# Two-layer token mixer with RWKV recurrence, sparse, latent and memory attention

A Trainium2 kernel in raw Bass, and a series of changes to it. Each change is traced through the code, then its result is given.

The kernel traces its operations into five engine queues, `pe`, `act`, `dve`, `pool` and `sp`; each operation carries tokens, that is semaphore and value pairs, which `emit` turns into `wait_ge` calls. Operations traced under the stream `""` go straight to `q.ops`, while those traced under a named stream are held until `interleave` merges the streams by a simple time model, placing an operation only after the producers of its tokens. Buffers carry `ready` and `free` tokens and PSUM banks `free` tokens, and `Stack.close` adds a barrier on every semaphore before SBUF is used again. Phase A projects the normalized input, phase 2 runs the recurrence (`pre`, `seq`) and the top-k attention (`index`, `attend`) as four merged streams, and `mix_out` multiplies by an output weight, adds the residual and normalizes over 16 tiles of 128 rows. `phase45` computes the second layer's attention, and `phase6` runs `mix_out` again to write the output.

## The inputs

The reference program's inputs, by name, type and shape:

~~~text
x: float32 [1, 2048, 1024]
norm_g: float32 [1, 1024]
w_in: float32 [1, 1024, 3076]
mu_shift: float32 [1, 1600]
w0: float32 [1, 512]
w_up: float32 [1, 32, 512]
a0: float32 [1, 512]
a_up: float32 [1, 32, 512]
k_k: float32 [1, 8, 64]
k_a: float32 [1, 8, 64]
r_k: float32 [1, 8, 64]
gn_g: float32 [1, 8, 64]
gn_b: float32 [1, 8, 64]
q_norm_g: float32 [1, 256]
kv_norm_g: float32 [1, 128]
w_uq: float32 [1, 256, 512]
w_uk: float32 [1, 8, 128, 64]
w_uv: float32 [1, 8, 128, 64]
w_qidx: float32 [1, 256, 256]
kidx_g: float32 [1, 64]
kidx_b: float32 [1, 64]
w_out: float32 [1, 1024, 1024]
final_g: float32 [1024]
mem_2: float32 [1, 256, 1024]
positions_2: int32 [1, 2048]
norm_g_l0_2: float32 [1024]
w_in_l0_2: float32 [1024, 1952]
q_norm_g_l0_2: float32 [384]
kv_norm_g_l0_2: float32 [256]
w_uq_l0_2: float32 [384, 1152]
w_ukv_l0_2: float32 [256, 1536]
mem_norm_g_l0_2: float32 [1024]
w_mem_kv_l0_2: float32 [1024, 512]
w_out_l0_2: float32 [1024, 1024]
norm_g_l1_2: float32 [1024]
w_in_l1_2: float32 [1024, 2048]
w_fnet_l1_2: float32 [4, 192, 192]
mem_norm_g_l1_2: float32 [1024]
w_mem_kv_l1_2: float32 [1024, 512]
w_out_l1_2: float32 [1024, 1024]
final_norm_g_2: float32 [1024]
~~~

## The kernel

This version passes the check below. Parts that the changes do not touch are left out, as marked.

~~~python
import math
from contextlib import ExitStack
import numpy as np
import concourse.bass as bass
from concourse import mybir
F32 = mybir.dt.float32
BF16 = mybir.dt.bfloat16
I32 = mybir.dt.int32
ALU = mybir.AluOpType
ACT = mybir.ActivationFunctionType
AX = mybir.AxisListType.X
T = 2048
D = 1024
NT = T // 128
C = 64
UT = 256
NC = UT // C
TOPK = 256
NEG = -3.0e38
BIAS = -1.0e30
DECAY = math.exp(-0.5)
K_ID, K_BLK, K_ONE, K_GM, K_LV, K_RS, K_SEL, K_NEG = 0, 128, 256, 384, 512, 1280, 1536, 1600
K_INV, K_PH, K_SGN, K_N = 1616, 1617, 1618, 1619
V_G1 = 0
V_MU = 8
V_MUL = 20
V_W0, V_A0, V_KK, V_KA, V_RK, V_GG, V_GB = 21, 25, 29, 33, 37, 41, 45
V_QN, V_KVN, V_IG, V_IB = 49, 51, 52, 53
V_G2, V_QN2, V_KVN2, V_GM = 54, 62, 65, 67
V_N = 75
def flat(toks):
    out = []
    for t in toks:
        if isinstance(t, list):
            out += flat(t)
        elif t is not None:
            out.append(t)
    return out
class Op:
    def __init__(self, fns, toks, sem, inc, value, cost, lag):
        self.fns, self.toks, self.sem, self.inc, self.value = fns, toks, sem, inc, value
        self.cost, self.lag = cost, lag
class Queue:
    def __init__(self, name, sem, cost=0.3):
        self.name, self.make, self.cost = name, sem, cost
        self.sems, self.count, self.held, self.ops, self.pending, self.stream = {}, {}, {}, [], {}, ""
    @property
    def sem(self):
        if self.stream not in self.sems:
            self.sems[self.stream] = self.make(f"s_{self.name}{self.stream}")
        return self.sems[self.stream]
    @property
    def n(self):
        return self.count.get(self.stream, 0)
    def after(self, *toks):
        self.pending.setdefault(self.stream, []).extend(flat(toks))
    def put(self, fns, sem, inc, value, cost, lag=0.12):
        op = Op(fns, self.pending.pop(self.stream, []), sem, inc, value, cost, lag)
        (self.held.setdefault(self.stream, []) if self.stream else self.ops).append(op)
    def __call__(self, fn, *toks, cost=None):
        return self.several([fn], *toks, cost=cost)
    def several(self, fns, *toks, cost=None):
        self.after(*toks)
        v = self.count[self.stream] = self.n + 1
        self.put(fns, self.sem, 1, v, self.cost if cost is None else cost)
        return (self.sem, v)
    def emit(self, e):
        seen = {}
        def wait(toks):
            for sem, v in toks:
                if seen.get(sem.name, 0) < v:
                    seen[sem.name] = v
                    e.wait_ge(sem, v)
        for op in self.ops:
            wait(op.toks)
            for fn in op.fns:
                i = fn(e)
            i.then_inc(op.sem, op.inc)
        wait(self.pending.get("", []))
class Chan:
    def __init__(self, sem):
        self.sem, self.n = sem, 0
    def __call__(self, q, out, in_, *toks):
        q.after(*toks)
        if self.n:
            q.after((self.sem, self.n))
        self.n += 16
        q.put([lambda e: e.dma_start(out, in_)], self.sem, 16, self.n, 0.1, 2.5)
        return (self.sem, self.n)
def interleave(queues, streams):
    done = {}
    open_ = {(op.sem.name, op.value) for q in queues for s in streams for op in q.held.get(s, [])}
    place = {(q.name, s): 0 for q in queues for s in streams}
    clock = {q.name: 0.0 for q in queues}
    while True:
        best = None
        for q in queues:
            for s in streams:
                ops, at = q.held.get(s, []), place[(q.name, s)]
                if at == len(ops):
                    continue
                toks = [(t[0].name, t[1]) for t in ops[at].toks]
                toks = [t for t in toks if t in open_]
                if any(t not in done for t in toks):
                    continue
                start = max([clock[q.name]] + [done[t] for t in toks])
                if best is None or (start, at / len(ops)) < best[0]:
                    best = ((start, at / len(ops)), q, s, ops[at])
        if best is None:
            break
        (start, _), q, s, op = best
        place[(q.name, s)] += 1
        clock[q.name] = start + op.cost
        done[(op.sem.name, op.value)] = start + op.cost + op.lag
        op.toks = q.pending.pop("", []) + op.toks
        q.ops.append(op)
    for q in queues:
        for s in streams:
            assert place[(q.name, s)] == len(q.held.get(s, []))
            q.held.pop(s, None)
class Bank:
    def __init__(self, t):
        self.t, self.free = t, []
class Buf:
    def __init__(self, t):
        self.t, self.ready, self.free = t, [], []
def span(ap):
    n = 1
    for d in ap.shape[1:]:
        n *= d
    return n
def program(nc, A, upto=6):
    ctx = ExitStack()
    with ctx:
        def sem(n):
            return ctx.enter_context(nc.semaphore(n))
        pe, act, dve, pool, sp = queues = [Queue(n, sem) for n in ("pe", "act", "dve", "pool", "sp")]
        chans = {}
        def dma(name, q, out, in_, *toks):
            if name not in chans:
                chans[name] = Chan(sem("d_" + name))
            return chans[name](q, out, in_, *toks)
        def now():
            return [(m, q.count[k]) for q in queues for k, m in q.sems.items()] + [(c.sem, c.n) for c in chans.values()]
        def barrier():
            t = now()
            for q in queues:
                q.after(t)
        def stream(name):
            for q in queues:
                q.stream = name
        def flow(*names):
            stream("")
            interleave(queues, names)
        big = ctx.enter_context(nc.psum_tensor("psum", [128, 4096], F32))
        banks = [Bank(big[:, 512 * i:512 * i + 512]) for i in range(8)]
        def mms(items, *toks):
            fns = []
            for it in items:
                if len(it) == 3:
                    fns.append(lambda e, it=it: e.transpose(it[0], it[1], it[2]))
                else:
                    fns.append(lambda e, it=it: e.matmul(it[0], it[1], it[2], start=it[3], stop=it[4],
                                                         skip_group_check=True))
            cost = sum(span(it[0]) * (0.00167 if len(it) > 3 else 0.00084) for it in items)
            return pe.several(fns, *toks, cost=cost)
        def d_tt(o, a, b, op, *toks):
            return dve(lambda e: e.tensor_tensor(o, a, b, op), *toks, cost=0.08 + 0.00104 * span(o))
        def d_ts(o, a, s1, s2, op0, op1, *toks):
            if op1 is None:
                return dve(lambda e: e.tensor_scalar(o, a, s1, None, op0), *toks, cost=0.08 + 0.0007 * span(o))
            return dve(lambda e: e.tensor_scalar(o, a, s1, s2, op0, op1), *toks, cost=0.08 + 0.0007 * span(o))
        def d_stt(o, a, s, b, op0, op1, *toks):
            return dve(lambda e: e.scalar_tensor_tensor(out=o, in0=a, scalar=s, in1=b, op0=op0, op1=op1), *toks,
                       cost=0.08 + 0.00104 * span(o))
        def d_copy(o, a, *toks):
            return dve(lambda e: e.tensor_copy(o, a), *toks, cost=0.08 + 0.0008 * span(o))
        def p_tt(o, a, b, op, *toks):
            return pool(lambda e: e.tensor_tensor(o, a, b, op), *toks, cost=0.15 + 0.0015 * span(o))
        def a_act(o, a, f, *toks, bias=0.0, scale=1.0, acc=None):
            if acc is None:
                return act(lambda e: e.activation(o, a, f, bias=bias, scale=scale), *toks,
                           cost=0.2 + 0.00083 * span(o))
            return act(lambda e: e.activation(o, a, f, bias=bias, scale=scale, accum_out=acc), *toks,
                       cost=0.35 + 0.00083 * span(o))
        def a_copy(o, a, *toks):
            return act(lambda e: e.activation(o, a, ACT.Copy), *toks, cost=0.2 + 0.00083 * span(o))
        def rep(ap, n):
            return ap.unsqueeze(1).broadcast_to([ap.shape[0], n, ap.shape[1]])
        def spread(ap, n):
            return ap.unsqueeze(2).broadcast_to([ap.shape[0], ap.shape[1], n])
        scratch = {}
        for name, shape in (("xnT", [D, T]), ("cqT", [256, T]), ("thT", [64, T]), ("gaT", [512, T]), ("yT", [D, T]),
                            ("x1", [T, D]), ("gT", [D, T]), ("y2T", [D, T])):
            scratch[name] = A[name] if name in A else nc.dram_tensor("scr_" + name, shape, F32, kind="Internal").ap()
        def feat(name):
            return scratch[name].rearrange("(k p) t -> p k t", p=128)
        stored = []
        cst = ctx.enter_context(nc.sbuf_tensor("cst", [128, K_N], F32))
        vec = ctx.enter_context(nc.sbuf_tensor("vec", [128, V_N], F32))
        half = ctx.enter_context(nc.sbuf_tensor("half", [128, 16], F32))
        t_cst = dma("cst", sp, cst[:, :], A["cst"])
        t_vec = dma("vec", act, vec[:, :], A["vec"])
        ident = cst[:, K_ID:K_ID + 128]
        blk = cst[:, K_BLK:K_BLK + 128]
        one = cst[:, K_ONE:K_ONE + 128]
        neghalf = cst[:, K_NEG:K_NEG + 16]
        def v(i, n=1, p0=0, p1=128):
            return vec[p0:p1, i:i + n]
        class Stack:
            def __init__(self):
                self.c = ExitStack()
            def sb(self, name, shape, dt=F32):
                return self.c.enter_context(nc.sbuf_tensor(name, shape, dt))
            def close(self):
                self.c.close()
                barrier()
        def rsqrt(o, ss, ms, scale, eps, *toks):
            t = pool(lambda e: e.tensor_scalar(ms, ss, scale, eps, ALU.mult, ALU.add), *toks)
            return pool(lambda e: e.tensor_tensor(o, ms, neghalf[:, 0:o.shape[1]], ALU.pow), t, t_cst)
        def norm_in(st, name, source, dst, gain, keep=None):
# ... lines 222 to 227 left out
            for i in range(NT):
                b, n = xin[i % 3], xn[i % 2]
                t = dma(f"{name}{i % 3}", sp, b.t[:, :], source[128 * i:128 * i + 128, :], b.free)
                tj = a_act(junk[:, :], b.t[:, :], ACT.Square, t, tj, acc=ss[:, i:i + 1])
                t2 = rsqrt(ss[:, 2 * NT + i:2 * NT + i + 1], ss[:, i:i + 1], ss[:, NT + i:NT + i + 1],
# ... lines 233 to 255 left out
        w_uv = P2.sb("w_uv", [128, 8, 64])
        t_wsm = [dma("w_uq", act, w_uq[:, :, :], A["w_uq"]), dma("w_qi", act, w_qi[:, :, :], A["w_qi"]),
                 dma("w_uk", act, w_uk[:, :, :], A["w_uk"]), dma("w_uv", act, w_uv[:, :, :], A["w_uv"])]
        def phase_a():
            st = Stack()
# ... lines 261 to 263 left out
            for k in range(8):
                stored.append(dma(f"xs{k}", sp, feat("xnT")[:, k, :], xnT[:, k, :], t_x))
            s1.close()
            wt = [Buf(st.sb(f"wt{i}", [128, 8, 128])) for i in range(3)]
            wl = st.sb("wl", [128, 8, 64])
            wx = st.sb("wx", [128, 8, 4])
            t_wl = dma("wl", act, wl[:, :, :], A["w_l"])
            t_wx = dma("wx", act, wx[:, :, :], A["w_x"])
            n = [0]
            nb = [0]
            def load(i):
                b = wt[n[0] % 3]
                b.ready = [dma(f"wt{n[0] % 3}", act, b.t[:, :, :], A["w_pre"][i], b.free)]
                n[0] += 1
                return b
            def bank():
                nb[0] += 1
                return banks[nb[0] % 8]
            def project(w, m, ch, *toks):
                k = bank()
                t = mms([(k.t[0:m, :], w[:, q, 0:m], xnT[:, q, 512 * ch:512 * ch + 512], q == 0, q == 7)
                         for q in range(8)], t_x, k.free, *toks)
                return k, t
# ... lines 287 to 303 left out
            for ch in range(4):
# ... lines 305 to 307 left out
                t_th += [a_act(th[0:32, 512 * ch:512 * ch + 512], th[0:32, 512 * ch:512 * ch + 512], ACT.Tanh, td)]
            stored.append(dma("th", sp, scratch["thT"], th[:, :], t_th, td))
            for what, tiles, ones, scale, e0 in (("q", 2, one, 1.0 / 256, 0), ("kv", 1, one, 1.0 / 128, 0),
                                                 ("ik", 1, blk, 1.0 / 64, 1)):
                ws = [load({"q": 0, "kv": 2, "ik": 3}[what] + j) for j in range(tiles)]
                for ch in range(4):
# ... lines 314 to 335 left out
                    if what == "q":
                        to = [d_stt(o.t[:, j, :], r.t[:, j, :], v(V_QN + j), z.t[:, :], ALU.mult, ALU.mult, t, o.free)
                              for j in range(2)]
                        o.free = [dma(f"cq{ch % 2}", sp, feat("cqT")[:, :, sl], o.t[:, :, :], to)]
                        stored.extend(o.free)
                    elif what == "kv":
# ... lines 342 to 356 left out
            for j in range(4):
                w = load(4 + j)
                for ch in range(4):
# ... lines 360 to 365 left out
                    s.free = [t2]
                    o.free = [dma(f"ga{ch % 2}", sp, feat("gaT")[:, j, 512 * ch:512 * ch + 512], o.t[:, 0, :], t2)]
                    stored.extend(o.free)
            st.close()
        phase_a()
        def rwkv():
# ... lines 372 to 386 left out
            LL = sb("LL", [128, 2, UT])
            PP = [Buf(sb(f"PP{i}", [128, 2, UT])) for i in range(2)]
# ... lines 389 to 395 left out
            AR = [Buf(sb(f"AR{i}", [128, NC, 2, C])) for i in range(2)]
            BK = sb("BK", [128, NC, 2, C])
            Gm = [Buf(sb(f"Gm{i}", [128, NC, 2, 2 * C])) for i in range(2)]
            BT = [Buf(sb(f"BT{i}", [128, NC, 128])) for i in range(2)]
            W = [Buf(sb(f"W{i}", [128, NC, 2, C])) for i in range(2)]
            Xu = [Buf(sb(f"Xu{i}", [128, NC, 128])) for i in range(2)]
            MV = [Buf(sb(f"MV{i}", [128, NC, C])) for i in range(2)]
# ... lines 403 to 406 left out
            Z = [Buf(sb(f"Z{i}", [128, C])) for i in range(2)]
            ZP = sb("ZP", [128, C])
            R = sb("R", [128, C])
# ... lines 410 to 415 left out
            A_, B_, C_, S_, Y_ = banks[0:5]
# ... lines 417 to 423 left out
            S = {"xl": [], "y1": []}
            nw = [0]
            def wload(i):
                b = wr[nw[0] % 4]
                b.ready = [dma(f"wr{nw[0] % 4}", sp, b.t[:, :, :], A["w_rw"][i], b.free)]
                nw[0] += 1
                return b
            xsf = feat("xnT")
            st = {"free": {}}
            F = st["free"]
            def fr(*names):
                return [F[n] for n in names if n in F]
            wnow = {}
            def pre(u):
                hp, tg = divmod(u, T // UT)
                i2 = u % 2
                if tg == 0:
                    for j in range(4):
                        wnow[(hp, j)] = wload(4 * hp + j)
                    lo.ready = [dma("lo", sp, lo.t[:, :, :], A["w_lo"][:, :, 128 * hp:128 * hp + 128], lo.free)]
                x, tb_ = xs, tb[i2]
                t_th = dma(f"thl{i2}", sp, tb_.t[:, :], scratch["thT"][:, UT * tg:UT * tg + UT], tb_.free)
                tx = dma("xsl", sp, x.t[:, :, :], xsf[:, :, UT * tg:UT * tg + UT], x.free)
                p, q = pb[i2], pb[1 - i2]
                if tg == 0:
# ... lines 449 to 454 left out
                for bk, pair in ((A_, (0, 1)), (B_, (2, 3))):
                    items = []
                    ws = [wnow[(hp, j)] for j in pair]
                    for n, w in enumerate(ws):
                        items += [(bk.t[:, UT * n:UT * n + UT], w.t[:, k, :], x.t[:, k, :], k == 0, k == 7)
                                  for k in range(8)]
                    t = mms(items[0:8], tx, bk.free, ws[0].ready, ws[1].ready)
                    t = mms(items[8:16])
                    for w in ws:
# ... lines 464 to 483 left out
                t1 = a_act(tw[:, 0, :], bk.t[:, 0:UT], ACT.Tanh, t, fr("tw"), t_h, bias=half[:, hp:hp + 1], scale=0.5)
                t2 = a_act(tw[:, 1, :], bk.t[:, UT:2 * UT], ACT.Tanh, t, t_h, bias=half[:, 4 + hp:5 + hp], scale=0.5)
                bk.free = [t2]
                t = d_tt(dd[:, :, :], p.t[:, :, 0:UT], p.t[:, :, 1:UT + 1], ALU.subtract, p.ready, fr("dd"))
                V, Vq = vx[i2], vx[1 - i2]
                t_r = d_stt(rk[:, 0, :], dd[:, 0, :], v(V_MU + 3 * hp), p.t[:, 0, 1:UT + 1], ALU.mult, ALU.add, t, fr("rk0"))
                t_kx = d_stt(rk[:, 1, :], dd[:, 1, :], v(V_MU + 3 * hp + 1), p.t[:, 1, 1:UT + 1], ALU.mult, ALU.add, t, fr("rk1"))
                if tg == 0:
                    t_v0 = pool(lambda e: e.memset(V.t[:, 0:C], 0.0), V.free)
                else:
                    t_v0 = pool(lambda e: e.tensor_copy(V.t[:, 0:C], Vq.t[:, UT:UT + C]), V.free, Vq.ready)
                t_vv = d_stt(V.t[:, C:C + UT], dd[:, 2, :], v(V_MU + 3 * hp + 2), p.t[:, 2, 1:UT + 1], ALU.mult, ALU.add, t, V.free)
                V.ready = [t_vv, t_v0]
                F["dd"] = t_vv
                p.free = [t_vv]
                t_ld = d_ts(lda[:, 0, :], tw[:, 0, :], -0.5 * DECAY, -0.5 * DECAY, ALU.mult, ALU.add, t1, fr("lda0"))
                t_a = d_ts(lda[:, 1, :], tw[:, 1, :], 0.5, 0.5, ALU.mult, ALU.add, t2, fr("lda1"))
                F["tw"] = t_a
                t_L = dve(lambda e: e.tensor_tensor_scan(LL[:, 0, :], cst[:, K_RS:K_RS + UT], lda[:, 0, :], 0.0,
                                                         ALU.mult, ALU.add), t_ld, fr("LL"), t_c)
                t_Lp = d_tt(LL[:, 1, :], LL[:, 0, :], lda[:, 0, :], ALU.subtract, t_L)
                F["lda0"] = t_Lp
                pp = PP[i2]
                t_P = a_act(pp.t[:, :, :], LL[:, :, :], ACT.Exp, t_Lp, pp.free)
                pp.ready = [t_P]
                t_Pi = a_act(Pi[:, :], LL[:, 0, :], ACT.Exp, t_L, fr("Pi"), scale=-1.0)
                F["LL"] = t_Pi
                t_k0 = d_ts(kk0[:, :], rk[:, 1, :], v(V_KK + hp), None, ALU.mult, None, t_kx, fr("kk0"))
                t = a_act(t1k[:, :], kk0[:, :], ACT.Square, t_k0, fr("t1k"))
                F["t1k"] = t = mms([(bk.t[:, 0:UT], blk, t1k[:, :], True, True)], t, bk.free)
                t = a_act(inv[:, :], bk.t[:, 0:UT], ACT.Sqrt, t, fr("inv"))
                bk.free = [t]
                t = d_ts(inv[:, :], inv[:, :], 1e-12, None, ALU.max, None, t)
                t_i = dve(lambda e: e.reciprocal(inv[:, :], inv[:, :]), t, cost=1.7)
                t_kn = d_tt(kkn[:, :], kk0[:, :], inv[:, :], ALU.mult, t_i)
                F["inv"] = t_kn
                t_u = d_ts(t1k[:, :], lda[:, 1, :], v(V_KA + hp), half[:, 8 + hp:9 + hp], ALU.mult, ALU.add, t_a, t_k, fr("t1k"))
                t_k2 = d_tt(k2[:, :], rk[:, 1, :], t1k[:, :], ALU.mult, t_u, fr("k2"))
                F["t1k"] = F["rk1"] = t_k2
                a_ = AR[i2]
                def ch(ap):
                    return ap.rearrange("p (c t) -> p c t", c=NC)
                t_al = d_stt(a_.t[:, :, 0, :], ch(pp.t[:, 1, :]), -1.0, ch(kkn[:, :]), ALU.mult, ALU.mult, t_P, t_kn, a_.free)
                t_rh = p_tt(a_.t[:, :, 1, :], ch(pp.t[:, 0, :]), ch(rk[:, 0, :]), ALU.mult, t_P, t_r, a_.free)
                a_.ready = [t_al, t_rh]
                t_b = d_tt(b1[:, :], kkn[:, :], lda[:, 1, :], ALU.mult, t_kn, t_al)
                F["lda1"] = t_b
                t_bq = d_stt(t1k[:, :], rk[:, 0, :], v(V_RK + hp), k2[:, :], ALU.mult, ALU.mult, t_k2, fr("t1k"))
                F["rk0"] = [t_bq, t_rh]
# ... lines 533 to 610 left out
            def seq(u):
                hp, tg = divmod(u, T // UT)
                i2 = u % 2
                a_, g, bt, w, xu, pp, mv = AR[i2], Gm[i2], BT[i2], W[i2], Xu[i2], PP[i2], MV[i2]
                z = Z[nz[0] % 2]
                if tg == 0:
                    z.ready = [pool(lambda e, z=z: e.memset(z.t[:, :], 0.0), z.free, z.ready)]
                ty = []
                for c in range(NC):
# ... lines 620 to 624 left out
                    t = mms(items, z.ready, a_.ready, g.ready, w.ready, S_.free)
                    t_zp = dve(lambda e, z=z, c=c: e.tensor_scalar(ZP[:, :], z.t[:, :], pp.t[:, 0, C * c + C - 1:C * c + C], None,
                                                                   ALU.mult), z.ready, pp.ready, fr("ZP"))
                    t_R = d_tt(R[:, :], S_.t[:, 0:64], mv.t[:, c, :], ALU.add, t, mv.ready, fr("R"))
                    t = mms([(S_.t[:, 64:128], xu.t[:, c, :], R[:, :], True, True)], t_R, xu.ready)
# ... lines 630 to 632 left out
                    t = mms([(S_.t[64 * e:64 * e + 64, 128:192], bt.t[:, c, 64 * e:64 * e + 64], w.t[:, c, e, :], True, True)
                             for e in range(2)], t1, t2, bt.ready)
                    t_z = d_stt(zn.t[:, :], S_.t[:, 128:192], pp.t[:, 0, C * c + C - 1:C * c + C], ZP[:, :],
                                ALU.mult, ALU.add, t, t_zp, zn.free)
                    zn.ready = [t_z]
# ... lines 638 to 649 left out
                mv.free = [t_R]
                pp.free = [t_z, ty] + a_.ready
                t = a_copy(ys[:, :], Y_.t[:, 0:UT], ty, fr("ys"))
                Y_.free = [t]
# ... lines 654 to 668 left out
                bn.free = s.free = [t]
                o.free = [dma(f"yo{i2}", sp, feat("yT")[:, hp, UT * tg:UT * tg + UT], o.t[:, :], t)]
                stored.extend(o.free)
            NU = 4 * (T // UT)
            for u in range(NU + 1):
                if u < NU:
                    stream("_pre")
                    pre(u)
                if u:
                    stream("_seq")
                    seq(u - 1)
        def dsa():
# ... lines 681 to 700 left out
            F = {}
            def fr(*names):
                return [F[n] for n in names if n in F]
            nx = [0]
            def index(b):
                N = 128 * (b + 1)
                c = cq[b % 2]
                tq = dma(f"cql{b % 2}", sp, c.t[:, :, :], feat("cqT")[:, :, 128 * b:128 * b + 128], c.free)
                k = D0
                t = mms([(k.t[:, 128 * m:128 * m + 128], w_uq[:, j, 128 * m:128 * m + 128], c.t[:, j, :], j == 0, j == 1)
# ... lines 711 to 762 left out
            def select(N, bi, t):
                s, junk = score.t[:, 0:N], bi.t[:, 0:N]
                f = cand.bitcast(F32)
                sgn, thr, kth, tx = cols[:, 0:1], cols[:, 1:2], cols[:, 2:3], cols[:, 3:4]
                s0, s1, s2, adj = cols[:, 4:5], cols[:, 5:6], cols[:, 6:7], cols[:, 7:8]
                need = cols[:, 8:9]
# ... lines 769 to 785 left out
                t = d_stt(adj, f[:, 0:1], adj, f[:, 0:1], ALU.mult, ALU.add, t)
                t = d_tt(tx, adj, sgn, ALU.mult, t)
                t = a_act(junk, s, ACT.Sign, t, bias=tx)
                t_j = a_act(s, junk, ACT.Relu, t, acc=s2)
                t_n = d_ts(need, s2, -1.0, float(TOPK), ALU.mult, ALU.add, t_j)
# ... lines 791 to 806 left out
            def attend(b):
                N = 128 * (b + 1)
                q, bi = qa[b % 2], bias[b % 2]
                g = gate[0]
                tg = dma("gal", sp, g.t[:, :, :], feat("gaT")[:, :, 128 * b:128 * b + 128], g.free)
                chunks = [(s0, min(512, N - s0)) for s0 in range(0, N, 512)]
                t_oT = []
                t_pend = None
                def scores(h):
                    p, m = Pb[h % 2], mx[h % 2]
                    tt = []
                    for n, (s0, w) in enumerate(chunks):
                        k = D1
                        t = mms([(k.t[:, 0:w], q.t[:, h, :], ckvT[:, s0:s0 + w], True, True)], q.ready, k.free)
# ... lines 821 to 824 left out
                        tt.append(t)
                    t = dve(lambda e: e.tensor_reduce(m.t[:, 4:5], m.t[:, 0:len(chunks)], AX, ALU.max, negate=True), tt)
                    t = a_act(p.t[:, 0:N], p.t[:, 0:N], ACT.Exp, t, tt, fr("sm"), bias=m.t[:, 4:5], acc=sm[:, h:h + 1])
                    m.free = [t]
# ... lines 829 to 853 left out
                def finish(h4, td):
# ... lines 855 to 868 left out
                              g.t[:, 2 * h4:2 * h4 + 2, :], ALU.mult, ALU.mult, t, tg, y.free)
                    k.free = [t]
                    if h4 == 1:
                        F["sm"] = g.free = t
                        y.free = [dma("ya", sp, feat("yT")[:, 4:8, 128 * b:128 * b + 128], y.t[:, :, :], t)]
                        stored.extend(y.free)
                scores(0)
                for h in range(8):
                    if h < 7:
                        scores(h + 1)
                    td = values(h)
                    if h % 4 == 3:
                        finish(h // 4, td)
                q.free = bi.free = [(pe.sem, pe.n), (dve.sem, dve.n)]
            for b in range(NT + 1):
                if b < NT:
                    stream("_index")
                    index(b)
                if b:
                    stream("_attend")
                    attend(b - 1)
        if upto >= 2:
            rwkv()
            dsa()
            flow("_seq", "_pre", "_attend", "_index")
        P2.close()
        def mix_out(st, sb, name, source, w_src, resid, gsrc, tile_done):
            w = st.sb(f"{name}_w", [128, 8, D])
            gf = sb(f"{name}_g", [128, D])
            t_w = [dma(f"{name}w{k}", (act, sp)[k % 2], w[:, k, :], w_src[k]) for k in range(8)]
            t_g = dma(f"{name}g", act, gf[:, :], gsrc)
            yt = [Buf(sb(f"{name}_y{i}", [128, 8, 128])) for i in range(2)]
            xr = [Buf(sb(f"{name}_r{i}", [128, D])) for i in range(2)]
            xo = [Buf(sb(f"{name}_o{i}", [128, D])) for i in range(2)]
            xg = [Buf(sb(f"{name}_q{i}", [128, D])) for i in range(2)]
            junk = sb(f"{name}_j", [128, D])
            ss = sb(f"{name}_ss", [128, 3 * NT])
            tj = [None]
            for i in range(NT):
                y, x, o, g = yt[i % 2], xr[i % 2], xo[i % 2], xg[i % 2]
                stream("_in")
                ty = dma(f"{name}y{i % 2}", sp, y.t[:, :, :], feat(source)[:, :, 128 * i:128 * i + 128], y.free)
                tx = dma(f"{name}r{i % 2}", sp, x.t[:, :], resid[128 * i:128 * i + 128, :], x.free)
                stream("_mm")
                to = []
                for n in range(2):
                    k = banks[2 * (i % 2) + n]
                    t = mms([(k.t, y.t[:, q, :], w[:, q, 512 * n:512 * n + 512], q == 0, q == 7) for q in range(8)],
                            ty, t_w, k.free)
                    y.free = [t]
                    t = d_tt(o.t[:, 512 * n:512 * n + 512], k.t, x.t[:, 512 * n:512 * n + 512], ALU.add, t, tx, o.free)
                    k.free = [t]
                    to.append(t)
                x.free = to
                tj[0] = a_act(junk[:, :], o.t[:, :], ACT.Square, to, tj[0], acc=ss[:, i:i + 1])
                t2 = rsqrt(ss[:, 2 * NT + i:2 * NT + i + 1], ss[:, i:i + 1], ss[:, NT + i:NT + i + 1], 1.0 / D, 1e-6, tj[0])
                t3 = d_stt(g.t[:, :], o.t[:, :], ss[:, 2 * NT + i:2 * NT + i + 1], gf[:, :], ALU.mult, ALU.mult,
                           t2, t_g, g.free)
                o.free = [t3, tj[0]]
                stream("_out")
                tile_done(i, g, t3)
            flow("_in", "_mm", "_out")
        def phase3(sb=None):
            P4 = Stack()
            hT = P4.sb("hT", [128, 8, T])
            st = Stack()
            sb = sb or st.sb
            hn = [Buf(sb(f"hn{i}", [128, D])) for i in range(2)]
            ss = st.sb("h_ss", [128, 3 * NT])
            junk = sb("h_j", [128, D])
            tj = [None]
            t_h = []
            def done(i, g, t):
                ts = dma(f"x1{i % 2}", sp, scratch["x1"][128 * i:128 * i + 128, :], g.t[:, :], t)
                stored.append(ts)
                tj[0] = a_act(junk[:, :], g.t[:, :], ACT.Square, t, tj[0], acc=ss[:, i:i + 1])
                t2 = rsqrt(ss[:, 2 * NT + i:2 * NT + i + 1], ss[:, i:i + 1], ss[:, NT + i:NT + i + 1], 1.0 / D, 1e-6, tj[0])
                n = hn[i % 2]
                t3 = d_ts(n.t[:, :], g.t[:, :], ss[:, 2 * NT + i:2 * NT + i + 1], None, ALU.mult, None, t2, n.free)
                g.free = [ts, tj[0], t3]
                for j in range(2):
                    k = banks[4 + (2 * i + j) % 4]
                    t4 = mms([(k.t[:, 128 * q:128 * q + 128], n.t[:, 512 * j + 128 * q:512 * j + 128 * q + 128], ident)
                              for q in range(4)], t3, k.free)
                    n.free = [t4]
                    t5 = d_tt(hT[:, 4 * j:4 * j + 4, 128 * i:128 * i + 128], k.t.rearrange("p (a b) -> p a b", a=4),
                              spread(v(V_G2 + 4 * j, 4), 128), ALU.mult, t4)
                    k.free = [t5]
                    t_h.append(t5)
            mix_out(st, sb, "m1", "yT", A["w_out"], A["x"], A["final_g"], done)
            st.close()
            return P4, hT, t_h
        def phase45():
# ... lines 962 to 965 left out
            KB = [Buf(sb5(f"KB{i}", [128, T])) for i in range(2)]
# ... lines 967 to 969 left out
            CS = sb5("CS", [128, T])
# ... lines 971 to 973 left out
            def carve(name, shape):
                n = shape[1] * (shape[2] if len(shape) > 2 else 1)
                x = next(x for x in spare if x[0].shape[1] - x[1] >= n)
                ap = x[0][:, x[1]:x[1] + n]
                x[1] += n
                return ap.rearrange("p (a b) -> p a b", a=shape[1]) if len(shape) > 2 else ap
            P4, hT, t_h = phase3(carve)
            st = Stack()
# ... lines 982 to 988 left out
            def load(i):
                b = wt[n[0] % 3]
                b.ready = [dma(f"w4{n[0] % 3}", act, b.t[:, :, :], A["w_in2"][i], b.free)]
                n[0] += 1
                return b
            def bank():
                nb[0] += 1
                return banks[nb[0] % 8]
# ... lines 997 to 999 left out
            kr = s2.sb("kr", [128, T])
            t = dma("pos", sp, posi[64:128, :], A["pos"])
            t = d_copy(an[64:128, :], posi[64:128, :], t)
            t = d_ts(an[64:128, :], an[64:128, :], cst[64:128, K_INV:K_INV + 1], None, ALU.mult, None, t)
# ... lines 1004 to 1019 left out
            def project(w, m0, m1, ch, *toks):
                k = bank()
                t = mms([(k.t[m0:m1, :], w[:, q, 0:m1 - m0], hT[:, q, 512 * ch:512 * ch + 512], q == 0, q == 7)
                         for q in range(8)], t_h, k.free, *toks)
                return k, t
# ... lines 1025 to 1067 left out
            for j in range(8):
                w = load(8 + j)
                for ch in range(4):
# ... lines 1071 to 1076 left out
                    s.free = [t2]
                    o.free = [dma(f"g4{ch % 2}", sp, feat("gT")[:, j, 512 * ch:512 * ch + 512], o.t[:, :], t2)]
                    stored.extend(o.free)
            st.close()
# ... lines 1081 to 1087 left out
            ss = st.sb("mss", [128, 6])
            t_wm = dma("wm", act, wm[:, :, :], A["w_mem"])
            tm = []
            tj = None
            for i in range(2):
                t = dma(f"mi{i}", sp, mi[i].t[:, :], A["mem"][128 * i:128 * i + 128, :])
                tj = a_act(junk[:, :], mi[i].t[:, :], ACT.Square, t, tj, acc=ss[:, i:i + 1])
                t2 = rsqrt(ss[:, 4 + i:5 + i], ss[:, i:i + 1], ss[:, 2 + i:3 + i], 1.0 / D, 1e-6, tj)
# ... lines 1096 to 1119 left out
            V = st.sb("V2", [128, NT, 768])
            t_wv = dma("w_v", act, w_v[:, :, :], A["w_v"])
            t_V = []
            for i in range(NT):
# ... lines 1124 to 1132 left out
            QB = [Buf(st.sb(f"QB{i}", [128, T])) for i in range(2)]
            Pb = [Buf(st.sb(f"P2{i}", [128, T])) for i in range(2)]
            pt = [Buf(st.sb(f"pt2{i}", [128, 512])) for i in range(4)]
            O = [Buf(st.sb(f"O{i}", [128, NT, 128])) for i in range(1)]
# ... lines 1137 to 1140 left out
            PTB = [banks[4], banks[5]]
            OB = [banks[6], banks[7]]
            SB = banks[0:4]
            npt = [0]
            nx = [0]
            def head_load(h):
                a = h % 2
                wq[a].ready = [dma(f"wq{a}", sp, wq[a].t[:, :, :], A["w_uq2"][h], wq[a].free)]
                wk[a].ready = [dma(f"wk{a}", sp, wk[a].t[:, :, :], A["w_uk2"][h], wk[a].free)]
# ... lines 1150 to 1170 left out
                def __init__(self, h, i, n):
                    self.h, self.i = h, i
                    self.p, self.m = Pb[n % 2], mx[n % 2]
                    self.tm, self.te, self.x = [], [], {}
                def qk(self, n):
                    kf, qf, m = KB[self.h % 2], QB[self.h % 2], self.m
                    t = mms([(SB[2 * n + j].t, qf.t[:, 128 * self.i:128 * self.i + 128],
                              kf.t[:, 1024 * n + 512 * j:1024 * n + 512 * j + 512], True, True) for j in range(2)],
                            SB[2 * n].free, qf.ready, kf.ready, t_K)
                    kf.free = qf.free = [t]
                    self.tm.append(dve(lambda e: e.tensor_reduce(m.t[:, n:n + 1], big[:, 1024 * n:1024 * n + 1024], AX, ALU.max),
                                       t, m.free))
                def exp(self):
                    p, m = self.p, self.m
                    t = d_ts(m.t[:, 2:3], m.t[:, 0:1], m.t[:, 1:2], -sc, ALU.max, ALU.mult, self.tm)
                    for n in range(2):
                        self.te.append(a_act(p.t[:, 1024 * n:1024 * n + 1024], big[:, 1024 * n:1024 * n + 1024], ACT.Exp,
                                             t, p.free, bias=m.t[:, 2:3], scale=sc, acc=m.t[:, 4 + n:5 + n]))
                        SB[2 * n].free = [self.te[-1]]
                def turn(self, c):
                    k, x = PTB[c % 2], pt[c]
                    t = mms([(k.t[:, 128 * j:128 * j + 128], self.p.t[:, 512 * c + 128 * j:512 * c + 128 * j + 128], ident)
                             for j in range(4)], self.te[c // 2], k.free)
                    cp = a_copy if c < 2 else d_copy
                    k.free = [cp(x.t[:, :], k.t, t, x.free)]
                    self.x[c] = k.free[0]
                    if c == 3:
                        self.p.free = [t]
# ... lines 1199 to 1211 left out
            O = O[0]
# ... lines 1213 to 1227 left out
                def store():
                    y.free = [dma(f"y2{ch % 2}", sp, feat("y2T")[:, j, sl], y.t[:, :], t)]
                    stored.extend(y.free)
# ... lines 1231 to 1274 left out
                def __init__(self, j, i):
                    self.j, self.i, self.b = j, i, i % 2
                def first(self):
                    j, i, b = self.j, self.i, self.b
                    kv = big[:, 1024 * b:1024 * b + 1024].rearrange("p (a b) -> p a b", a=2)[:, :, 0:256]
                    k, m, p = SB[2 * b], mx[b], Pb[b]
                    t = mms([(kv[:, e, :], qm[64 * e:64 * e + 64, j, 128 * i:128 * i + 128],
                              kmT[64 * e:64 * e + 64, j, :], True, True) for e in range(2)], k.free)
                    t = dve(lambda e: e.tensor_reduce(m.t[:, 0:2], kv, AX, ALU.max), t, m.free)
                    t = d_ts(m.t[:, 2:4], m.t[:, 0:2], -msc, None, ALU.mult, None, t)
                    self.te = [a_act(p.t[:, 256 * e:256 * e + 256], kv[:, e, :], ACT.Exp, t, p.free,
                                     bias=m.t[:, 2 + e:3 + e], scale=msc, acc=m.t[:, 4 + e:5 + e]) for e in range(2)]
                    k.free = self.te
                    self.tr = dve(lambda e: e.reciprocal(m.t[:, 6:8], m.t[:, 4:6]), self.te)
                def second(self):
                    b, p = self.b, Pb[self.b]
                    k, x = PTB[b], pt[b]
                    t = mms([(k.t[:, 128 * q:128 * q + 128], p.t[:, 128 * q:128 * q + 128], ident) for q in range(4)],
                            self.te, k.free)
                    p.free = [t]
                    k.free = [a_copy(x.t[:, :], k.t, t, x.free)]
                    self.x = k.free
                def third(self):
                    j, i, b = self.j, self.i, self.b
                    ob, x, m = OB[0], pt[b], mx[b]
                    t = mms([(ob.t[:, 64 * e:64 * e + 64], x.t[:, 256 * e + 128 * q:256 * e + 128 * q + 128],
                              vm[:, q, 128 * j + 64 * e:128 * j + 64 * e + 64], q == 0, q == 1)
                             for e in range(2) for q in range(2)], self.x, ob.free)
                    x.free = [t]
                    t = d_tt(O.t[:, i, :].rearrange("p (a b) -> p a b", a=2), ob.t[:, 0:128].rearrange("p (a b) -> p a b", a=2),
                             spread(m.t[:, 6:8], 64), ALU.mult, t, self.tr, ofree[i // 4])
                    ob.free = [t]
                    m.free = [t]
                    oready[i // 4].append(t)
# ... lines 1309 to 1325 left out
        def phase6():
            st = Stack()
            def done(i, g, t):
                ts = dma(f"out{i % 2}", sp, A["out"][128 * i:128 * i + 128, :], g.t[:, :], t)
                stored.append(ts)
                g.free = [ts]
            mix_out(st, st.sb, "m2", "y2T", A["w_out2"], scratch["x1"], A["final_g2"], done)
            st.close()
# ... lines 1334 to 1344 left out
            def _(e):
                sp.emit(e)
            @block.scalar
            def _(e):
                act.emit(e)
            @block.vector
            def _(e):
                dve.emit(e)
            @block.tensor
            def _(e):
                pe.emit(e)
            @block.gpsimd
            def _(e):
                pool.emit(e)
def constants():
# ... lines 1360 to 1376 left out
    c[64:128, K_INV] = np.tile(inv, 4)
# ... lines 1378 to 1381 left out
def arrange(inp):
    g = {k: np.asarray(a) for k, a in inp.items()}
    f = np.ascontiguousarray
    def cols(x):
        return x.reshape(-1, 128).T
    w_in = g["w_in"][0]
    def tile(w, c):
        return w[:, c].reshape(8, 128, len(c)).transpose(1, 0, 2)
# ... lines 1390 to 1400 left out
    vec[:, V_IG] = np.tile(g["kidx_g"][0], 2)
    vec[:, V_IB] = np.tile(g["kidx_b"][0], 2)
# ... lines 1403 to 1440 left out
def kernel(**inputs):
    import concourse.bacc as _bacc
    from concourse.bass_utils import run_bass_kernel_spmd as _run
    nc = _bacc.Bacc("TRN2", target_bir_lowering=False, num_devices=1)
    arrays = arrange(inputs)
    A = {k: nc.dram_tensor("in_" + k, a.shape, mybir.dt.from_np(a.dtype), kind="ExternalInput").ap()
         for k, a in arrays.items()}
    A["out"] = nc.dram_tensor("out_0", (T, D), F32, kind="ExternalOutput").ap()
    program(nc, A)
    r = _run(nc, [{"in_" + k: a for k, a in arrays.items()}], core_ids=[0])
    return r.results[0]["out_0"].reshape(1, T, D)
~~~

## The check

Each version is built for the chip and then run in the instruction-level simulator with its race detector on. The run must end, and the outputs must be finite and agree with the reference within bounds. A version can fail by a data race (a PSUM bank conflict among them), a semaphore race, a deadlock, NaN or inf, wrong values, a read of memory that it has not written, or a refusal by the build. The simulator fills memory that was never written with NaN and refuses most reads of bytes that still belong to an earlier tile.

## Change 1, to the kernel above

This one passes the check and is taken as given; a later change starts from it.

~~~diff
--- before.py
+++ after.py
@@ -95,7 +95,7 @@
     while True:
         best = None
         for q in queues:
-            for s in streams:
+            for rank, s in enumerate(streams):
                 ops, at = q.held.get(s, []), place[(q.name, s)]
                 if at == len(ops):
                     continue
@@ -104,8 +104,8 @@
                 if any(t not in done for t in toks):
                     continue
                 start = max([clock[q.name]] + [done[t] for t in toks])
-                if best is None or (start, at / len(ops)) < best[0]:
-                    best = ((start, at / len(ops)), q, s, ops[at])
+                if best is None or (start, rank) < best[0]:
+                    best = ((start, rank), q, s, ops[at])
         if best is None:
             break
         (start, _), q, s, op = best
@@ -149,9 +149,6 @@
         def stream(name):
             for q in queues:
                 q.stream = name
-        def flow(*names):
-            stream("")
-            interleave(queues, names)
         big = ctx.enter_context(nc.psum_tensor("psum", [128, 4096], F32))
         banks = [Bank(big[:, 512 * i:512 * i + 512]) for i in range(8)]
         def mms(items, *toks):
@@ -890,12 +887,13 @@
         if upto >= 2:
             rwkv()
             dsa()
-            flow("_seq", "_pre", "_attend", "_index")
+            stream("")
+            interleave(queues, ["_seq", "_pre", "_attend", "_index"])
         P2.close()
         def mix_out(st, sb, name, source, w_src, resid, gsrc, tile_done):
             w = st.sb(f"{name}_w", [128, 8, D])
             gf = sb(f"{name}_g", [128, D])
-            t_w = [dma(f"{name}w{k}", (act, sp)[k % 2], w[:, k, :], w_src[k]) for k in range(8)]
+            t_w = [dma(f"{name}w{k}", act, w[:, k, :], w_src[k]) for k in range(8)]
             t_g = dma(f"{name}g", act, gf[:, :], gsrc)
             yt = [Buf(sb(f"{name}_y{i}", [128, 8, 128])) for i in range(2)]
             xr = [Buf(sb(f"{name}_r{i}", [128, D])) for i in range(2)]
@@ -906,10 +904,8 @@
             tj = [None]
             for i in range(NT):
                 y, x, o, g = yt[i % 2], xr[i % 2], xo[i % 2], xg[i % 2]
-                stream("_in")
                 ty = dma(f"{name}y{i % 2}", sp, y.t[:, :, :], feat(source)[:, :, 128 * i:128 * i + 128], y.free)
-                tx = dma(f"{name}r{i % 2}", sp, x.t[:, :], resid[128 * i:128 * i + 128, :], x.free)
-                stream("_mm")
+                tx = dma(f"{name}r{i % 2}", act, x.t[:, :], resid[128 * i:128 * i + 128, :], x.free)
                 to = []
                 for n in range(2):
                     k = banks[2 * (i % 2) + n]
@@ -925,9 +921,8 @@
                 t3 = d_stt(g.t[:, :], o.t[:, :], ss[:, 2 * NT + i:2 * NT + i + 1], gf[:, :], ALU.mult, ALU.mult,
                            t2, t_g, g.free)
                 o.free = [t3, tj[0]]
-                stream("_out")
                 tile_done(i, g, t3)
-            flow("_in", "_mm", "_out")
+            return
         def phase3(sb=None):
             P4 = Stack()
             hT = P4.sb("hT", [128, 8, T])
~~~

## Change 2, to the kernel above

~~~diff
--- before.py
+++ after.py
@@ -906,10 +906,8 @@
             tj = [None]
             for i in range(NT):
                 y, x, o, g = yt[i % 2], xr[i % 2], xo[i % 2], xg[i % 2]
-                stream("_in")
                 ty = dma(f"{name}y{i % 2}", sp, y.t[:, :, :], feat(source)[:, :, 128 * i:128 * i + 128], y.free)
-                tx = dma(f"{name}r{i % 2}", sp, x.t[:, :], resid[128 * i:128 * i + 128, :], x.free)
-                stream("_mm")
+                tx = dma(f"{name}r{i % 2}", act, x.t[:, :], resid[128 * i:128 * i + 128, :], x.free)
                 to = []
                 for n in range(2):
                     k = banks[2 * (i % 2) + n]
~~~

The change removes the `_in` and `_mm` stream switches from `mix_out`, keeps `_out` and the closing `flow`, and moves the residual load from `sp` to `act`. Two things are to be checked: whether the operations of every tile, traced under `""` or `_out`, reach `q.ops` in an order that satisfies their tokens, and whether the `tx` load on `act` still waits for `x.free`.

The `flow` of phase 2 leaves every queue at `""`. The weight and gain loads and tile 0, up to `t3`, are therefore traced under `""` and go straight to `q.ops`, taking the pending barriers with them. `stream("_out")` then holds `done(0)`, and with no further switch tiles 1 to 15 are traced under `_out` whole. At the end `flow("_in", "_mm", "_out")` finds nothing held in the first two streams. With one stream per queue, `interleave` appends each queue's operations in trace order behind tile 0. Every token names an earlier traced operation, so the head that is earliest in the trace is always eligible and all are placed. The `""` tokens of tile 0 are not in `open_`, but they stay in `op.toks`, and `emit` waits for them.

`tx` goes through `Chan`, which calls `q.after(*toks)` on whichever queue it is given, here `act`. Tile 2 carries tile 0's two add tokens on the `""` semaphore of `dve`; tile 3 carries tile 1's on the `_out` semaphore. Each `xr` buffer is thus rewritten only after both adds have read it, and those adds never depend on a later `act` operation.

Verdict: it passes the check.

Result: the version passed the check.

## Change 3, to the kernel above

~~~diff
--- before.py
+++ after.py
@@ -95,7 +95,7 @@
     while True:
         best = None
         for q in queues:
-            for s in streams:
+            for rank, s in enumerate(streams):
                 ops, at = q.held.get(s, []), place[(q.name, s)]
                 if at == len(ops):
                     continue
@@ -895,7 +895,7 @@
         def mix_out(st, sb, name, source, w_src, resid, gsrc, tile_done):
             w = st.sb(f"{name}_w", [128, 8, D])
             gf = sb(f"{name}_g", [128, D])
-            t_w = [dma(f"{name}w{k}", (act, sp)[k % 2], w[:, k, :], w_src[k]) for k in range(8)]
+            t_w = [dma(f"{name}w{k}", act, w[:, k, :], w_src[k]) for k in range(8)]
             t_g = dma(f"{name}g", act, gf[:, :], gsrc)
             yt = [Buf(sb(f"{name}_y{i}", [128, 8, 128])) for i in range(2)]
             xr = [Buf(sb(f"{name}_r{i}", [128, D])) for i in range(2)]
~~~

The change adds an unused `rank` to the stream loop in `interleave` and issues all eight `mix_out` weight loads from `act`. Two things are to be checked: whether the first `sp` operation placed from `_in` carries the barrier tokens pending under `""`, and whether each `mix_out` matmul still waits for all eight weight loads through `t_w`.

`P2.close()` runs `barrier` while the streams are `""`, so `sp.pending[""]` holds `now()`, including the `yo0`, `yo1` and `ya` channels that wrote `yT`. With all weight loads on `act`, `sp` traces nothing under `""` in `mix_out`, and `ty` and `tx` are held under `_in`. `put` pops only `pending["_in"]` for them, so the barrier stays. When `interleave` places the first `sp` operation it sets `op.toks = q.pending.pop("", []) + op.toks`. That operation waits for the barrier, and every later `sp` load or store is issued behind it. The added `rank` enters no key, since the comparison is still `(start, at / len(ops))`.

`t_w` is a list of eight tokens, one per channel `m1w0` to `m1w7`, each with value 16. `mms` receives `ty, t_w, k.free`, and `flat` opens the list, so `pe` waits for all eight before the first product; the DMA page of the Trainium skill states that only the full 16 means the data has landed. The loads enter `act`'s `q.ops` before any held operation, so none waits for a matmul of `mix_out`.

Verdict: it passes the check.

Result: the version passed the check.

## Change 4, on top of change 2

~~~diff
--- before.py
+++ after.py
@@ -890,12 +890,13 @@
         if upto >= 2:
             rwkv()
             dsa()
-            flow("_seq", "_pre", "_attend", "_index")
+            stream("")
+            interleave(queues, ["_seq", "_pre", "_attend", "_index"])
         P2.close()
         def mix_out(st, sb, name, source, w_src, resid, gsrc, tile_done):
             w = st.sb(f"{name}_w", [128, 8, D])
             gf = sb(f"{name}_g", [128, D])
-            t_w = [dma(f"{name}w{k}", (act, sp)[k % 2], w[:, k, :], w_src[k]) for k in range(8)]
+            t_w = [dma(f"{name}w{k}", act, w[:, k, :], w_src[k]) for k in range(8)]
             t_g = dma(f"{name}g", act, gf[:, :], gsrc)
             yt = [Buf(sb(f"{name}_y{i}", [128, 8, 128])) for i in range(2)]
             xr = [Buf(sb(f"{name}_r{i}", [128, D])) for i in range(2)]
@@ -923,9 +924,8 @@
                 t3 = d_stt(g.t[:, :], o.t[:, :], ss[:, 2 * NT + i:2 * NT + i + 1], gf[:, :], ALU.mult, ALU.mult,
                            t2, t_g, g.free)
                 o.free = [t3, tj[0]]
-                stream("_out")
                 tile_done(i, g, t3)
-            flow("_in", "_mm", "_out")
+            return
         def phase3(sb=None):
             P4 = Stack()
             hT = P4.sb("hT", [128, 8, T])
~~~

The change drops the last stream switch and the `flow` call from `mix_out`, inlines `flow` for phase 2, and issues all the `mix_out` weight loads from `act`. Two things are to be checked: whether every queue's stream is `""` throughout `mix_out`, so that its operations go straight to `q.ops`, and whether the trace order on `act` and `sp` is free of circular waits.

Phase 2 calls `stream("")` before `interleave(queues, ["_seq", "_pre", "_attend", "_index"])`, so every queue enters `mix_out` at `""`. The loop of `mix_out` now holds no `stream` call, and neither do the two `done` callbacks. `put` therefore takes the branch `self.ops` for each operation, nothing is held, and the `return` leaves nothing behind. The barrier of `P2.close()` also lies under `""`: the first weight load pops it on `act`, and the first `ty` on `sp`.

In `phase3`, on `act` stand eight weight loads, the gain load, then per tile `tx`, the Square of `mix_out` and the Square of `done`. On `sp` stand per tile `ty` and the `x1` store. The store of tile i waits for `t3`, which goes back through `rsqrt`, the Square, the two adds and the matmuls to `ty`, `tx` and the weights, all traced earlier. `ty` of tile i+2 waits for the matmuls of tile i, `tx` for its adds, and `t3` for its store through `g.free`. Every queue keeps trace order and every wait points backward in it, so there is no circle.

Verdict: it passes the check.

Result: the version passed the check.

## Change 5, on top of change 1

~~~diff
--- before.py
+++ after.py
@@ -904,8 +904,10 @@
             tj = [None]
             for i in range(NT):
                 y, x, o, g = yt[i % 2], xr[i % 2], xo[i % 2], xg[i % 2]
+                stream("_in")
                 ty = dma(f"{name}y{i % 2}", sp, y.t[:, :, :], feat(source)[:, :, 128 * i:128 * i + 128], y.free)
-                tx = dma(f"{name}r{i % 2}", act, x.t[:, :], resid[128 * i:128 * i + 128, :], x.free)
+                tx = dma(f"{name}r{i % 2}", sp, x.t[:, :], resid[128 * i:128 * i + 128, :], x.free)
+                stream("_mm")
                 to = []
                 for n in range(2):
                     k = banks[2 * (i % 2) + n]
~~~

The change puts the `_in` and `_mm` stream switches back into the `mix_out` loop and moves the residual load from `act` to `sp`. Two things are to be checked: whether every operation held under `_in` and `_mm` is later placed in `q.ops`, and whether the barriers and operations traced after `mix_out` go to a stream that `emit` sends out.

`put` appends to `held` whenever `self.stream` is set, and `emit` walks only `self.ops`. In the version it starts from, the call of `interleave` names `_seq`, `_pre`, `_attend` and `_index`, runs before `mix_out`, and `mix_out` ends in a bare `return`. So `ty` and `tx`, held under `_in`, and the matmuls, adds, Squares and `tile_done` operations, held under `_mm`, are never placed.

The eight weight loads and the gain load are traced before the first switch, so `act` does issue them, and each raises its own semaphore to 16. Their readers are the matmuls, through `t_w`, and `t3`, through `t_g`; both are held. After the loop the queues stay at `_mm`, so the barrier of `st.close()` goes to `pending["_mm"]`, while `emit` finishes with `self.pending.get("", [])`. That holds at most the barrier of `P2.close()`, taken before these loads. Nine increments are left with no engine ordered after them.

A second fault is that the stores to `A["out"]` are lost as well. The unwaited increments are met first, because the detector judges the program's end before outputs are compared.

Verdict: it fails with a semaphore race.

Result: the version failed with a semaphore race.

~~~text
SemaphoreRace: The program ends on core 0 but no engine of the core is ordered after these semaphore increments. Wait for each on core 0 before the program ends (a plain Pool drain also waits for Pool's own DMAs):
  semaphore $160 d_m1w0: Activation (I-4832) (incremented it to 16)
  semaphore $161 d_m1w1: Activation (I-4833) (incremented it to 16)
  semaphore $162 d_m1w2: Activation (I-4834) (incremented it to 16)
  semaphore $163 d_m1w3: Activation (I-4835) (incremented it to 16)
  semaphore $164 d_m1w4: Activation (I-4836) (incremented it to 16)
  semaphore $165 d_m1w5: Activation (I-4837) (incremented it to 16)
  semaphore $166 d_m1w6: Activation (I-4838) (incremented it to 16)
  semaphore $167 d_m1w7: Activation (I-4839) (incremented it to 16)
  semaphore $168 d_m1g: Activation (I-4840) (incremented it to 16)
~~~
